# A change to a kernel

A Trainium2 kernel in raw Bass. Each change is traced through the code before it is run; then its result is given, and at the end why.

## The inputs

From the reference program:

~~~python
D_MODEL = 1024
BATCH = 1
SEQ = 512
DEPTH = 1
HEAD_DIM = 64
ROPE_DIM = HEAD_DIM // 4
ROPE_THETA = 500000.0
Q_BLOCK = 128
EPS = 1e-6
NEG_INF = -1e30
FORCED_SCORE = 1e6
NSA_HEADS = 8
NSA_KV_HEADS = 2
NSA_GROUP = NSA_HEADS // NSA_KV_HEADS
CMP_LEN = 32
CMP_STRIDE = 16
CMP_HIDDEN = 128
SLC_BLOCK = 64
SLC_TOPN = 8
WINDOW = 512
DSA_HEADS = 8
KV_LORA = 128
NOPE_DIM = HEAD_DIM - ROPE_DIM
IDX_HEADS = 8
IDX_DIM = 64
IDX_TOPK_MAX = 256
D_FF = ((8 * D_MODEL + 3 * 256 - 1) // (3 * 256)) * 256
IN_SPLITS = (NSA_HEADS * HEAD_DIM,) + (NSA_KV_HEADS * HEAD_DIM,) * 6 + (
    3 * NSA_HEADS, DSA_HEADS * HEAD_DIM, KV_LORA, ROPE_DIM, IDX_HEADS * IDX_DIM, IDX_DIM, IDX_HEADS)
IN_WIDTH = sum(IN_SPLITS)
CTX_LEN = 256
GRID_W = 64
N_MOD = 9
D_FF_2 = 2816
M_HEADS = 4
M_HD = 128
M_W = M_HEADS * M_HD
CONV_W = 3
CHUNK = 128
POOL_WINDOWS = (2, 4, 8, 16)
POOL_GROUPS = len(POOL_WINDOWS)
POOL_W = 512
POOL_GW = POOL_W // POOL_GROUPS
MIX_W = M_W + POOL_W
def setup_inputs(seed=0):
    out = dict(first_inputs(seed))
    for name, value in second_inputs(seed + 1).items():
        if name != "x":
            out[name + "_2"] = value
    return out
def setup_inputs(seed=0):
    import zlib
    import numpy as np
    out = dict(_drawn_inputs(seed))
    spreads = {}
    factors = {'g_post_mix': 2.681,
     'g_post_ffn': 3.366,
     'cmp_b1': 49.474,
     'cmp_b2': 24.174,
     'g_kv_norm': 3.978,
     'conv_b_2': 4.337,
     'i_bias_2': 8.0,
     'head_norm_2': 18.969,
     'cmp_pe': 5.314,
     'pool_scale_2': 4.537}
    for name, (base, spread) in spreads.items():
        noise = np.random.default_rng([zlib.crc32(name.encode()), seed]).standard_normal(out[name].shape)
        drawn = base * np.exp(spread * noise) if base else spread * noise
        out[name] = __import__('jax').numpy.asarray(drawn.astype(out[name].dtype))
    for name, factor in factors.items():
        out[name] = (out[name] * factor).astype(out[name].dtype)
    return out
~~~

## The kernel

This version passes the check below. Parts that the changes do not touch are left out, as marked.

~~~python
import itertools
from contextlib import ExitStack
import numpy as np
import concourse.bass as bass
from concourse import mybir
F32 = mybir.dt.float32
ALU = mybir.AluOpType
ACT = mybir.ActivationFunctionType
AX = mybir.AxisListType
P = 128
D = 1024
KT = D // P
SEQ = 512
CTX = 256
TOK = CTX + SEQ
QT = SEQ // P
# ... lines 17 to 23 left out
MH = 4
CH = TOK // P
CC = CTX // P
# ... lines 27 to 62 left out
MODS_FIRST = 6
# ... lines 64 to 71 left out
LOG_EXP = "natural_log_exp_and_others"
# ... lines 73 to 81 left out
        self.sem, self.n = sem, 0
# ... lines 83 to 87 left out
    def __init__(self, sem, base=0):
        self.sem, self.base = sem, base
    def wait(self, eng, n):
        eng.wait_ge(self.sem, self.base + n)
    def close(self, n):
        self.base += n
def weight_items(A):
# ... lines 95 to 97 left out
    def block(name, w, a, b, width=None):
# ... lines 99 to 122 left out
    wi, wo = A["ffn_w_in_2"][0, 0], A["ffn_w_out_2"][0, 0]
# ... lines 124 to 171 left out
class Ring:
# ... lines 173 to 183 left out
        for i, (_, parts) in enumerate(self.items):
# ... lines 185 to 201 left out
    def left(self, sem, value):
# ... lines 203 to 210 left out
    K = Fields()
    with ExitStack() as ctx:
        def sb(name, shape, stack=ctx):
            return stack.enter_context(nc.sbuf_tensor(name, shape, F32))
        K.nc, K.A = nc, A
        K.ps = [ctx.enter_context(nc.psum_tensor(f"ps{i}", [P, 512], F32)) for i in range(8)]
        K.ring = Ring(nc, A, sb("ring", [P, RING, RW]))
        K.x = sb("x_res", [P, KT, TOK])
        K.h = sb("h_act", [P, KT, TOK])
        K.cst = sb("cst", [P, NCONST])
        K.ones = sb("ones", [P, P])
        K.eps = sb("eps", [P, 1])
        K.par = [sb(f"par{g}", [P, PCOL[g]]) for g in range(3)]
        K.cc1 = sb("cc1", [P, KT])
        K.cc2 = sb("cc2", [P, KT, 2])
        K.mod1 = sb("mod1", [P, 48])
        K.mod2 = sb("mod2", [P, 72, 2])
        K.coef = sb("coef", [P, 13, KT])
        K.sq = sb("sq", [P, 2, 512])
        K.tmp = sb("tmp", [P, 2, 512])
        K.rstd = sb("rstd", [P, 2, 512])
        K.folded = sb("mod_folded", [P, 2, 32])
        K.act = Steps(nc.alloc_semaphore("act_step"))
        K.dve = Steps(nc.alloc_semaphore("dve_step"))
        K.pool = Steps(nc.alloc_semaphore("pool_step"))
        K.sem = nc.alloc_semaphore
        K.sb = sb
        K.gate_w = K.cst[:, CONST["rot"][0]:CONST["rot"][1]]
        K.gates_in, K.row_mm = nc.alloc_semaphore("gates_in"), nc.alloc_semaphore("row_mm")
        K.mod_sum, K.mod_mm = nc.alloc_semaphore("mod_sum"), nc.alloc_semaphore("mod_mm")
        K.mods_summed = K.mods_turned = 0
        K.norm_sems = {n: Tally(nc.alloc_semaphore(f"norm_{n}")) for n in ("sq", "mm", "std", "tmp")}
        K.out_mm = nc.alloc_semaphore("out_mm")
        K.fast = {n: nc.alloc_semaphore(f"fast_{n}") for n in FAST_COUNTS}
        K.fast_base = {n: 0 for n in FAST_COUNTS}
        K.tail = {n: nc.alloc_semaphore(f"tail_{n}") for n in TAIL_SEMS}
        K.tail_base = {n: 0 for n in TAIL_SEMS}
        K.spill = nc.dram_tensor("x_spill", (P, KT, SEQ), F32, kind="Internal").ap()
        K.spilled, K.restored = nc.alloc_semaphore("x_spilled"), nc.alloc_semaphore("x_restored")
        K.c = lambda name: K.cst[:, CONST[name][0]:CONST[name][1]]
# ... lines 251 to 253 left out
        K.p = par
# ... lines 255 to 257 left out
def const(K, name, rows=P):
# ... lines 259 to 262 left out
        sem = K.sem
# ... lines 264 to 378 left out
def start_scalar(K, S, act):
    A = K.A
# ... lines 381 to 407 left out
        act.activation(S.unused[t], S.xr[t], ACT.Square, accum_out=S.ss[:, 0, t:t + 1]).then_inc(S.squared, 1)
# ... lines 409 to 448 left out
        last = pe.matmul(K.ps[6][:, P * t:P * t + P], K.ones[:, :], K.tmp[:, 0, P * t:P * t + P], start=True, stop=True)
# ... lines 450 to 460 left out
        last = pe.transpose(S.ctx_bank(k)[:, t * P:t * P + P], S.cr[t][:, k * P:k * P + P], const(K, "ident"))
    last.then_inc(S.turned, 1)
def start_sync(K, S, sp):
    A = K.A
# ... lines 465 to 477 left out
def modulation_vectors(K, name):
    kind, n = name
# ... lines 480 to 482 left out
def modulation_steps(K, dve, name, sums, folded=True):
# ... lines 484 to 527 left out
    for _ in modulation_steps(K, dve, name, lambda m, v: K.sq[:, m % 2, :], False):
# ... lines 529 to 534 left out
        last = pe.matmul(K.ps[7][0:1, :], K.cc1[:, k:k + 1], w[:, k, :], start=(k == 0), stop=(k == KT - 1))
# ... lines 536 to 540 left out
        last = pe.matmul(K.ps[7][:, c:c + 1], S.row[:, c * P:c * P + P], K.ones[0:1, 0:1], start=True, stop=True)
# ... lines 542 to 547 left out
        last = pe.matmul(K.ps[7][:, 4 * n + c:4 * n + c + 1], K.sq[:, m % 2, c * P:c * P + P], K.ones[:, 0:1], start=True,
                         stop=True)
# ... lines 550 to 570 left out
        last = dve.tensor_tensor(dst, src, b, ALU.add)
# ... lines 572 to 576 left out
        M = Fields()
        M.q = K.sb("q_t", [P, 4, SEQ], st)
        M.kv = K.sb("kv_t", [P, 4, SEQ], st)
        M.dq = K.sb("dq_t", [P, 4, SEQ], st)
        M.rows = K.sb("row_cols", [P, QT, NROWC], st)
        M.early = K.sb("latent_only", [P, 4, SEQ], st)
        M.cT = M.early[:, 0, :]
        M.kd = K.sb("dsa_k", [P, 4, SEQ], st)
        M.vd = K.sb("dsa_v", [P, QT, SEQ], st)
        M.sel = K.sb("picked", [P, QT, SEQ], st)
        M.kc = K.sb("kc_t", [P, NCMP], st)
        M.vc = K.sb("vc_rows", [P, 2, HD], st)
        M.b2v = K.sb("b2_rows", [NCMP, HD], st)
        M.gkv = K.sb("gkv_rows", [P, P], st)
        M.wuk = M.early[:, 1, :].rearrange("p (h e) -> p h e", h=HEADS)
        M.wuv = M.early[:, 2, :].rearrange("p (h e) -> p h e", h=HEADS)
        M.kr = M.early[0:ROPE, 3, :]
        M.small_in = K.sem("m1_small_in")
# ... lines 595 to 613 left out
        M.p = [K.sq[:, i, :] for i in range(2)] + [M.early[:, i, :] for i in range(4)]
        M.pt = [t[:, i, :] for t in (K.tmp, turned) for i in range(2)]
        M.stat = K.sb("soft_stat", [P, 6, 4], st)
        M.mod = K.sb("mod_half", [P, 2, 4, SEQ], st)
# ... lines 618 to 631 left out
def context_up(K, X, pe, f, columns=None, parts=(0, 1), ready=None):
# ... lines 633 to 652 left out
        last = pe.matmul(K.ps[7][:, CTX:2 * CTX], w[:, k, 1, a:a + P], K.h[:, k, 0:CTX], start=(k == 0),
                         stop=(k == KT - 1))
# ... lines 655 to 661 left out
def context_down(K, X, pe, d, columns=None):
# ... lines 663 to 674 left out
        last = pe.matmul(context_bank(K, d), w[:, f, :], X.hid_at(f), start=(f == 0), stop=(f == FT - 1))
# ... lines 676 to 708 left out
def project_1(K, M):
# ... lines 710 to 714 left out
    S = Start(K, M)
# ... lines 716 to 765 left out
    with nc.Block() as block:
# ... lines 767 to 844 left out
        def _(act):
            start_scalar(K, S, act)
            def apply(k):
                act.wait_ge(scaled, k + 1)
                h = K.h[:, k, 0:CTX]
                act.activation(h, h, ACT.Identity, bias=K.mod2[:, k, 1:2],
                               scale=K.coef[:, 7, k:k + 1]).then_inc(ctx_act, 1)
            act.wait_ge(S.ctx_kept, KT)
            act.wait_ge(S.diag, QT)
            start_scaled(K, S, act, 1)
            for k in range(2):
                act.activation(ctx_sq[k], K.x[:, k, 0:CTX], ACT.Square).then_inc(stat_sq, 1)
            for i, (item, j, dst, rows, rope) in enumerate(t_tiles):
                act.wait_ge(mm, i + 1)
                if rope and i >= 3:
                    act.wait_ge(roped, sum(t[4] for t in t_tiles[:i - 2]))
                act.activation(M.raw[0:rows, i % 3, :] if rope else dst, bank(i)[0:rows, :],
                               ACT.Copy).then_inc(rawd, 1)
                if i + 2 < STAT:
                    act.wait_ge(stat_mm, i + 1)
                    act.activation(ctx_sq[i % 2], K.x[:, i + 2, 0:CTX], ACT.Square).then_inc(stat_sq, 1)
                if i == STAT:
                    act.wait_ge(stat_mm, STAT)
                    act.activation(M.cstd[:, :], ctx_sum, ACT.Ln, bias=K.eps[:, 0:1], scale=1.0 / D).then_inc(ctx_act, 1)
                    act.wait_ge(ctx_act, 1)
                    act.activation(M.cstd[:, :], M.cstd[:, :], ACT.Exp, scale=-0.5).then_inc(stat, 1)
                if i == 15:
                    act.wait_ge(coefs, 3)
                if 15 <= i:
                    for k in range(3 * (i - 15), min(3 * (i - 15) + 3, KT)):
                        apply(k)
        @block.gpsimd
        def _(pool):
            pool.memset(M.vc[:, :, :], 0.0)
            pool.wait_ge(stat, 1)
            for k in range(KT):
                pool.tensor_tensor(K.h[:, k, 0:CTX], K.x[:, k, 0:CTX], M.cstd[:, :], ALU.mult).then_inc(scaled, 1)
        @block.vector
        def _(dve):
            start_vector(K, S, dve)
            steps = itertools.chain.from_iterable(early_steps(dve, n) for n in range(MODS_FIRST))
# ... lines 886 to 957 left out
def selector(K, M):
    nc = K.nc
    kk_in, sq, std, nrm, ct, ctk, kvm, kvk, sig = (K.sem(f"lc_{n}") for n in (
# ... lines 961 to 978 left out
    with ExitStack() as st, nc.Block() as block:
# ... lines 980 to 1084 left out
        def _(act):
# ... lines 1086 to 1108 left out
            for t in range(QT):
                act.activation(squares[:, t * P:t * P + P], M.rows[:, t, ROWC["dckv"][0]:ROWC["dckv"][1]], ACT.Square,
                               accum_out=M.ss[:, 0, t:t + 1]).then_inc(sq, 1)
            act.wait_ge(sq, QT)
            act.activation(M.ss[:, 1, :], M.ss[:, 0, :], ACT.Ln, bias=K.eps[:, 0:1], scale=1.0 / P).then_inc(sq, 1)
            act.wait_ge(sq, QT + 1)
            act.activation(M.ss[:, 1, :], M.ss[:, 1, :], ACT.Exp, scale=-0.5).then_inc(std, 1)
# ... lines 1116 to 1151 left out
            for half in range(2):
                act.dma_start(M.kd[64 * half:64 * half + ROPE, :, :],
                              M.kr[:, :].unsqueeze(1).broadcast_to([ROPE, 4, SEQ])).then_inc(kk_in, 16)
# ... lines 1155 to 1176 left out
        def _(pool):
            for i in range(2):
                pool.tensor_scalar(M.kk[:, i, 2, 0:32:2], K.p("cmp_pe", 16 * i, 16), 1.0, None,
                                   ALU.mult).then_inc(offset, 1)
            pool.wait_ge(K.spilled, 16)
            for f in range(3):
                context_product(K, M.X, pool, f)
            first, out = HEADS * (QT - 2), relu_out[0]
            n = first
            pool.wait_ge(acc, n)
            for u in range(first, first + HEADS // 2):
                pool.wait_ge(rel, u + 1)
                pool.tensor_scalar(relu_out[u % 8], relu_out[u % 8], weight_of(u), None, ALU.mult).then_inc(acc, 1)
                n += 1
                if u > first:
                    pool.wait_ge(acc, n)
                    pool.tensor_tensor(out, out, relu_out[u % 8], ALU.add).then_inc(acc, 1)
                    n += 1
            for f in range(3, CTX_SCORER):
                context_product(K, M.X, pool, f)
        @block.vector
        def _(dve):
# ... lines 1199 to 1225 left out
            def centre(r):
# ... lines 1227 to 1237 left out
                dve.tensor_tensor(pc, pc, mx.unsqueeze(2).broadcast_to([P, HEADS, NCMP]), ALU.subtract).then_inc(cen, 1)
            def divide(r):
# ... lines 1240 to 1248 left out
                dve.tensor_tensor(pc, pc, mx.unsqueeze(2).broadcast_to([P, HEADS, NCMP]), ALU.mult).then_inc(pr, 1)
# ... lines 1250 to 1278 left out
        def _(sp):
            for i in range(2):
                for g in range(2):
                    src = M.kv[64 * g:64 * g + 64, i, :]
                    sp.dma_start(M.kk[0:64, i, g, :], src).then_inc(kk_in, 16)
                    sp.dma_start(M.kk[64:128, i, g, 0:SEQ - 1], src[:, 1:SEQ]).then_inc(kk_in, 16)
            for n, i in enumerate((0, 0, 1)):
                sp.dma_start(w2[:, n, :], K.A["cmp_w2"][0, i]).then_inc(w2in, 16)
            K.ring.load_ahead(sp)
            sp.wait_ge(kk_in, 16 * 10)
def attention(K, M):
    nc = K.nc
    qk, mxd, ex, pd, tr, ptk, pv, ok = (K.sem(f"at_{n}") for n in (
# ... lines 1292 to 1317 left out
    def late_steps(dve, j):
# ... lines 1319 to 1323 left out
        for k in range(KT):
# ... lines 1325 to 1335 left out
            if kk == 3:
                half_done.append((K.dve.sem, K.dve.n))
            yield
        yield from modulation_fold(K, dve, m, 1, late_sums)
    with nc.Block() as block:
        @block.tensor
        def _(pe):
            def scores(i):
# ... lines 1344 to 1346 left out
                for half in range(2):
                    q, k, _ = operands(i, half)
                    pe.matmul(K.ps[half][:, 0:(r + 1) * P], q, k[:, 0:(r + 1) * P], start=True,
                              stop=True).then_inc(qk, 1)
            def turn(i):
# ... lines 1352 to 1377 left out
            columns = {f: ("ada", 4 + j) for j, f in enumerate((12, 15, 18, 20))}
# ... lines 1379 to 1396 left out
        def _(dve):
            def maximum(i, half):
# ... lines 1399 to 1401 left out
                dve.wait_ge(qk, u + 1)
# ... lines 1403 to 1419 left out
            steps = itertools.chain.from_iterable(late_steps(dve, j) for j in range(8))
# ... lines 1421 to 1471 left out
        def _(sp):
            ada = K.A["w_ada"][0].rearrange("(k p) n -> p k n", p=P)
            def late(j):
                for half in range(2):
                    if j:
                        sp.wait_ge(*half_done[2 * (j - 1) + half])
                    sp.dma_start(M.mod[:, half], ada[:, 4 * half:4 * half + 4, 512 * (4 + j):512 * (5 + j)]).then_inc(
                        late_in[half].sem, 16)
            late(0)
            K.ring.load_ahead(sp, ("ctx_up", 7))
            late(1)
            K.ring.load_ahead(sp, ("ctx_up", 8))
            late(2)
            K.ring.load_ahead(sp, ("ctx_up", 10))
            late(3)
            K.ring.load_ahead(sp, ("ctx_down", 0))
            late(4)
            K.ring.load_ahead(sp, ("ctx_down", 2))
            late(5)
            K.ring.load_ahead(sp, ("ctx_down", 4))
            late(6)
            K.ring.load_ahead(sp, ("ctx_down", 6))
            late(7)
            K.ring.load_ahead(sp)
            sp.wait_ge(X.down, KT)
            sp.dma_start(K.x[:, :, CTX:TOK], K.spill).then_inc(K.restored, 16)
# ... lines 1498 to 1507 left out
    both = min(max(first, MODS_BOTH), end)
# ... lines 1509 to 1525 left out
class Tail:
    def __init__(self, K, y, pieces, gain, squares=None, scale=None, shift=None):
# ... lines 1528 to 1530 left out
        self.last = [i for i, piece in enumerate(pieces) if piece[3] == "sum"]
        self.first_squares = len(NEW_PIECES) + (2 if pieces is OUT_PIECES else 0)
        self.s = {n: Tally(K.tail[n], K.tail_base[n]) for n in TAIL_SEMS}
        counts = dict(squared=len(pieces), scaled=len(pieces), added=len(self.adds), y_sum=2, y_root=2, turned=4, x_new=6)
# ... lines 1535 to 1540 left out
NEW_PIECES = ((0, 4), (4, 6), (6, KT))
# ... lines 1542 to 1546 left out
def y_square(K, T, act, i, src):
    S = T.s
    k, a, b, kind = T.pieces[i]
# ... lines 1550 to 1554 left out
        before = [j for j in range(i) if j % 2 == i % 2 and T.pieces[j][3] == "add"]
# ... lines 1556 to 1559 left out
def y_add(K, T, dve, i):
    S = T.s
    k, a, b, kind = T.pieces[i]
# ... lines 1563 to 1566 left out
    dve.tensor_tensor(acc, acc, K.sq[:, i % 2, a:b], ALU.add).then_inc(S["added"].sem, 1)
def y_sum(K, T, pe, t):
    S, i = T.s, T.last[t]
# ... lines 1570 to 1576 left out
    for _ in range(n):
        pe.matmul(K.ps[bank][:, 0:P], K.ones[:, :], K.ones[:, :], start=True, stop=True)
def y_root(K, T, act, t):
# ... lines 1580 to 1582 left out
    act.activation(r, r, ACT.Exp, scale=-0.5).then_inc(T.s["y_root"].sem, 1)
def x_update(K, T, dve, t):
    S = T.s
# ... lines 1586 to 1607 left out
def x_fold(K, T, dve):
    sq, n = T.squares[0], len(NEW_PIECES)
    T.s["x_sq"].wait(dve, n)
    dve.tensor_tensor(sq[:, 0:4, :], sq[:, 0:4, :], sq[:, 4:KT, :], ALU.add).then_inc(T.s["x_sq"].sem, 1)
    T.s["x_sq"].wait(dve, n + 1)
    dve.tensor_tensor(sq[:, 0:2, :], sq[:, 0:2, :], sq[:, 2:4, :], ALU.add).then_inc(T.s["x_sq"].sem, 1)
# ... lines 1614 to 1618 left out
def x_root(K, T, act, t):
# ... lines 1620 to 1622 left out
    act.activation(r, r, ACT.Exp, scale=-0.5).then_inc(T.s["x_root"].sem, 1)
# ... lines 1624 to 1639 left out
    x_normed(K, T, dve, 0)
    x_update(K, T, dve, 1)
    x_normed(K, T, dve, 1)
# ... lines 1643 to 1649 stand in the diff
    return O
def out_fields(K, name, call, W, gain, scale, shift, banks, begun=0, context=False):
    O = out_products(Fields(), name, banks, begun)
    O.context = context
    O.mm = Tally(K.out_mm, call * len(OUT_PIECES))
    flat = W.hid[:, :, :, :].rearrange("p a f n -> p (a f n)")
    y = flat[:, 0:KT * SEQ].rearrange("p (k n) -> p k n", k=KT)
    O.T = Tail(K, lambda k0, k1, a, b: y[:, k0:k1, a:b], OUT_PIECES, gain, W.squares, scale, shift)
    if context:
        O.sq, O.sums, O.log, O.rstd_done, O.scaled, O.done = (K.sem(f"po_{n}") for n in (
            "sq", "sums", "log", "rstd", "scaled", "coefs"))
        O.total, O.rstd = K.ps[4][:, 0:CTX], W.side[:, 0:CTX]
        O.squares, O.z = ([W.side[:, CTX * i:CTX * i + CTX] for i in at] for at in ((1, 2), (3, 4)))
    return O
def out_piece(K, O, pe, i, ks, last=False):
    d, a, b, _ = OUT_PIECES[i]
    w = K.ring.take(pe, (O.name, d // 4)).rearrange("p (k n) -> p k n", k=KT)
    for k in ks:
        ins = pe.matmul(K.ps[O.banks[i]][:, 0:b - a], w[:, k, (d % 4) * P:(d % 4) * P + P],
                        K.h[:, k, CTX + a:CTX + b], start=(k == O.first(i)), stop=(last and k == ks[-1]),
                        skip_group_check=True)
    return ins
def out_tensor(K, O, pe):
    for i in range(len(OUT_PIECES)):
        if i >= 3:
            O.T.s["scaled"].wait(pe, i - 2)
        out_piece(K, O, pe, i, range(4) if i < O.begun else range(KT), True).then_inc(O.mm.sem, 1)
        if i in (KT + 3, 2 * KT - 1):
            K.ring.left(O.mm.sem, O.mm.base + i + 1)
        if O.context and i < 4:
            for k in (2 * i, 2 * i + 1):
                pe.wait_ge(O.sq, k + 1)
# ... lines 1682 to 1687 left out
def out_scalar(K, O, act):
    def squares(*ks):
        for k in ks:
            if k >= 2:
                act.wait_ge(O.sums, k - 1)
            act.activation(O.squares[k % 2], K.h[:, k, 0:CTX], ACT.Square).then_inc(O.sq, 1)
# ... lines 1694 to 1697 left out
    for i, (d, a, b, _) in enumerate(OUT_PIECES):
# ... lines 1699 to 1702 left out
        if O.context and i == 3:
# ... lines 1704 to 1706 left out
            act.activation(O.rstd, O.rstd, ACT.Exp, scale=-0.5).then_inc(O.rstd_done, 1)
# ... lines 1708 to 1809 left out
def fast_tensor(K, F, pe):
# ... lines 1811 to 1845 left out
    for f in range(FT):
# ... lines 1847 to 1887 left out
        if F.context and f == FT - 4:
            N = K.norm_sems
            for k in range(KT):
                if k % 4 == 0:
                    N["sq"].wait(pe, k // 4 + 1)
# ... lines 1893 to 2020 left out
def fast_scalar(K, F, act):
# ... lines 2022 to 2046 left out
    for u in range(UNITS):
# ... lines 2048 to 2050 left out
        if u == FT:
            act.preload_act_table_set(LOG_EXP)
            if F.context:
# ... lines 2054 to 2057 left out
                act.activation(r, r, ACT.Exp, scale=-0.5).then_inc(N["std"].sem, 1)
        S["c11"].wait(act, u + 1)
        if u < FT:
# ... lines 2061 to 2065 left out
            if F.context and u == FT - 6:
                act.wait_ge(K.mod_mm, MODS_START + 8 + MODS_FFN[1][-1] + 1)
                for i, dst in enumerate((K.sq, K.tmp)):
                    act.activation(dst[:, :, :].rearrange("p a (c n) -> p (a c) n", n=CTX),
                                   K.x[:, 4 * i:4 * i + 4, 0:CTX], ACT.Square).then_inc(N["sq"].sem, 1)
# ... lines 2071 to 2090 left out
def fast_vector(K, F, dve):
    S, T, N = F.S, F.T, K.norm_sems
    steps = iter(())
# ... lines 2094 to 2106 left out
    for u in range(UNITS):
# ... lines 2108 to 2148 left out
        if 0 <= c < len(F.late) and u % 2 == F.call:
            steps = modulation_steps(K, dve, ("mod", F.late[c]), late)
# ... lines 2151 to 2206 left out
            def _(pe):
                out_tensor(K, O, pe)
                fast_tensor(K, F0, pe)
                fast_tail_tensor(K, F0, pe)
                fast_tensor(K, F1, pe)
                x_sum(K, F1.T, pe, 0, 0)
                x_sum(K, F1.T, pe, 0, 1)
                y_sum(K, F1.T, pe, 1)
                pe.wait_ge(K.gates_in, 32)
                value_rows(K, pe, 0, *value_banks(K, 0))
                x_sum(K, F1.T, pe, 1, 0)
                x_sum(K, F1.T, pe, 1, 1)
                value_rows(K, pe, 1, *value_banks(K, 1))
                F1.T.s["h"].wait(pe, KT)
                value_rows(K, pe, CC, *value_banks(K, CC))
            @block.scalar
            def _(act):
                out_scalar(K, O, act)
                fast_scalar(K, F0, act)
                tail_scalar(K, F0.T, act)
                fast_scalar(K, F1, act)
                tail_scalar(K, F1.T, act)
                x_square(K, F1.T, act, 1)
                x_root(K, F1.T, act, 1)
                h_scaled(K, F1.T, act, 1, range(KT))
            @block.gpsimd
            def _(pool):
                fast_gpsimd(K, F0, pool)
                fast_gpsimd(K, F1, pool)
            @block.vector
            def _(dve):
                out_vector(K, O, dve)
                fast_vector(K, F0, dve)
                tail_vector(K, F0.T, dve)
                fast_vector(K, F1, dve)
                tail_vector(K, F1.T, dve)
            @block.sync
            def _(sp):
                w2, n = K.A["w_in_2"][0][D - P:D, :], 512 - V_LAST
                sp.dma_start(K.gate_w[:, 0:n], w2[:, M_V + V_LAST:M_V + 512]).then_inc(K.gates_in, 16)
                sp.dma_start(K.gate_w[:, n:P], w2[:, M_G:M_POOL]).then_inc(K.gates_in, 16)
                K.ring.load_ahead(sp, "o")
DIRS = {0: list(range(CH)), 1: [c for c in range(CC)][::-1] + [c for c in range(CC, CH)][::-1]}
def stage_mixer_2(K, out):
    with ExitStack() as st:
# ... lines 2252 to 2263 left out
        M.chunk_rows = K.nc.dram_tensor("m_chunk_rows", (2, QT, MH, P), F32, kind="Internal").ap()
        bc = K.sb("m_bc", [64 + MH, 2, CH, P], st)
        M.bc = [bc[32 * i:32 * i + MH] for i in range(3)]
        M.spent = K.cst[:, CONST["cos"][0]:CONST["causal"][1]]
        with ExitStack() as st2:
            M.gr = K.sb("gate_rows", [P, CH, 16], st2)
# ... lines 2270 to 2272 left out
def mix_inputs(K, M, st):
    nc, A = K.nc, K.A
# ... lines 2275 to 2280 stand in the diff
    one = K.sb("g_one", [MH, P], st)
    mi = K.sb("g_m", [MH, 2, CH + 1], st)
    g = M.kr[0:MH].rearrange("p c h d -> p (c h d)").rearrange("p (k t) -> p k t", k=4)
    ln = M.spent[0:MH, :].rearrange("p (d t) -> p d t", d=2)
    b, wk = ln, ln
    cm = g[:, 2:4, :]
    wq = [K.rstd[:, i, :].rearrange("p (h e) -> p h e", h=MH) for i in range(2)]
    cu = [t[:, :, :].rearrange("p a b -> p (a b)")[:, 0:TOK] for t in (K.sq, K.tmp)]
# ... lines 2289 to 2292 left out
    with nc.Block() as block:
        @block.tensor
        def _(pe):
            def turn(c):
                pe.wait_ge(rk, 2 * c + (2 if c < CC else 1))
# ... lines 2298 to 2311 left out
            for j in range(MH):
                latents, context = u_banks(j)
                if j == 1:
                    pe.wait_ge(g0, CH)
                if j >= 2:
                    pe.wait_ge(tile_kept, j - 1)
                for k in range(KT):
                    wt = w[:, k, j * P:j * P + P]
# ... lines 2320 to 2345 left out
            last.then_inc(tb, 1)
            pe.wait_ge(q_in, 32)
            pe.wait_ge(tile_kept, MH)
            for i in range(2 * MH):
                h = i // 2
                pe.wait_ge(sl, h + 1)
                if i >= 2:
                    pe.wait_ge(qk, i - 1)
# ... lines 2354 to 2362 left out
            last.then_inc(tb, 1)
            for c in range(CH):
                if c >= 2:
                    pe.wait_ge(qk, 2 * MH + c - 1)
# ... lines 2367 to 2371 left out
        def _(act):
# ... lines 2373 to 2378 left out
            act.wait_ge(g0, CH + 1)
# ... lines 2380 to 2400 left out
            for i in range(2 * MH):
                act.wait_ge(qm, i + 1)
                h = i // 2
                act.activation((M.q if i % 2 == 0 else M.k)[:, h, :], K.ps[i % 2][:, :], ACT.Copy,
                               scale=1.0 if i % 2 == 0 else P ** -0.5).then_inc(qk, 1)
            act.wait_ge(tb, 1)
            for c in range(CH):
# ... lines 2408 to 2418 stand in the diff
                pool.wait_ge(tile_kept, MH + j + 1)
                pool.tensor_scalar(M.o[:, j, :], M.o[:, j, :], K.p("head_norm_2", j, 1), None, ALU.mult)
        @block.vector
        def _(dve):
# ... lines 2423 to 2446 left out
            dve.wait_ge(g0, CH)
# ... lines 2448 to 2487 left out
            dve.wait_ge(tb, 1)
# ... lines 2489 to 2491 left out
        def _(sp):
            for i, src in enumerate((A["i_bias_2"], A["f_bias_2"])):
                sp.dma_start(bias[:, i, :], src[0].rearrange("d h -> h d"),
                             allow_slow_non_contiguous=True).then_inc(w_in, 16)
            for i, src in enumerate((A["w_q_2"], A["w_k_2"])):
                sp.dma_start(wq[i], src[0].rearrange("h d e -> d h e")).then_inc(q_in, 16)
            K.ring.load_ahead(sp)
            sp.wait_ge(chunks, 1)
            for d in range(2):
                sp.dma_start(M.chunk_rows[d].rearrange("c h t -> h c t"), M.bc[0][:, d, CC:CH, :]).then_inc(M.spread_out, 16)
            sp.wait_ge(M.spread_out, 32)
            rows = M.chunk_rows.rearrange("d c h t -> (d c h t)").unsqueeze(0)
            sp.dma_start(M.spread[:, :, :, :, :].rearrange("p d c h t -> p (d c h t)"),
                         rows.broadcast_to([P, 2 * QT * MH * P])).then_inc(M.spread_in, 16)
def box_rows(g, c):
    lo = 2 ** g
    hi = lo - 1
    return max(2 * c - hi, 0), min(2 * c + 2 + lo, SEQ // 64)
# ... lines 2510 to 2516 stand in the diff
        K.fast_base[spent] += counts[n]
    for n, spent in (("kept", "turned"), ("fill", "x_sq")):
        sem[n] = Tally(K.tail[spent], K.tail_base[spent])
        K.tail_base[spent] += QT + 8
    steps = [(d, DIRS[d][n], n) for n in range(CH) for d in range(2)]
# ... lines 2522 to 2528 stand in the diff
    def pair_bank(first, h):
        return K.ps[first + h // 2][:, (h % 2) * (P + 1):(h % 2 + 1) * (P + 1)]
# ... lines 2531 to 2537 stand in the diff
        C = [K.sb(f"m_state{d}", [P, MH, P + 1], st) for d in range(2)]
# ... lines 2539 to 2545 stand in the diff
        rows = lambda c: K.x[:, 2 * c:2 * c + 2, 0:CTX]
        mixed = [K.rstd[:, i, :] for i in range(2)]
        token = lambda c: slice((c - CC) * P, (c - CC) * P + P)
        with nc.Block() as block:
            @block.tensor
            def _(pe):
# ... lines 2552 to 2577 left out
                def turn(i):
                    sem["t"].wait(pe, i + 1)
                    for h in range(MH):
                        last = pe.transpose(K.ps[turn_bank[i]][:, h * P:h * P + P], heads(K.sq[:, i % 2, :])[:, h, :],
                                            const(K, "ident"))
                    last.then_inc(sem["turn"].sem, 1)
                o = u = 0
                state = {0: 1, 1: 2}
                for s, (d, c, n) in enumerate(steps):
                    at = state[d]
                    fill(s)
# ... lines 2589 to 2598 stand in the diff
                            last = pe.matmul(pair_bank(5, h), wk[u % 2][:, h, :], M.v[:, c, h, :], start=True, stop=True)
                        last.then_inc(sem["u"].sem, 1)
                        u += 1
                        state[d] = 2 + u
                    if c >= CC:
                        if o == 0:
                            sem["qkk"].wait(pe, QT)
                        else:
                            sem["wi"].wait(pe, o)
                        sem["st"].wait(pe, at)
                        for h in range(MH):
                            last = pe.matmul(pair_bank(1, h), M.q[:, h, token(c)], C[d][:, h, :], start=True, stop=True)
                        last.then_inc(sem["inter"].sem, 1)
                        if o:
# ... lines 2613 to 2619 stand in the diff
                            turn(0)
                O = out_products(Fields(), "out2", OUT2_BANKS, OUT2_BEGUN)
# ... lines 2622 to 2632 stand in the diff
            @block.scalar
            def _(act):
                def weights(o):
                    d, c, n = outs[o]
                    sem["w"].wait(act, o + 1)
                    for h in range(MH):
                        last = act.activation(w(o)[:, h, :], w(o)[:, h, :], ACT.Exp,
                                              bias=M.rw[:, d, c, 0, h:h + 1])
                    last.then_inc(sem["e1"].sem, 1)
                def inter(o):
# ... lines 2643 to 2649 stand in the diff
                    last.then_inc(sem["wi"].sem, 1)
                def kept(s):
                    sem["fill"].wait(act, s + 1)
# ... lines 2653 to 2655 left out
                    else:
                        g, half = divmod(s - QT, 2)
                        if half == 0:
                            act.activation(mixed[g % 2], K.ps[7][:, :], ACT.Copy).then_inc(sem["kept"].sem, 1)
                        else:
# ... lines 2661 to 2668 stand in the diff
                    sem["sq"].wait(act, i + 1)
                    K.act.link(act, act.activation(hs[:, i, 1, :], hs[:, i, 0, :], ACT.Ln, bias=K.eps[:, 0:1],
# ... lines 2671 to 2705 stand in the diff
                    if o == 0:
                        dve.wait_ge(M.spread_in, 16)
                    dve.tensor_tensor(w(o), w(o), tri, ALU.add).then_inc(sem["w"].sem, 1)
                def scaled(i):
                    sem["sd"].wait(dve, i + 1)
                    if i >= 2:
                        sem["turn"].wait(dve, i - 1)
                    r = hs[:, i, 1, :].unsqueeze(2).broadcast_to([P, MH, P])
                    dve.tensor_tensor(heads(K.sq[:, i % 2, :]), H(left[i]), r, ALU.mult).then_inc(sem["t"].sem, 1)
                def finish(i):
                    sem["turn"].wait(dve, i + 1)
# ... lines 2717 to 2719 left out
                def total(o):
                    d, c, n = outs[o]
                    t, (den, r) = tot[:, o % 2], (inv[:, o % 2, i, :] for i in range(2))
                    sem["nd"].wait(dve, o + 1)
                    sem["wi"].wait(dve, o + 1)
# ... lines 2725 to 2727 left out
                    last.then_inc(sem["tot"].sem, 1)
                    sem["tot"].wait(dve, o + 1)
                    link(dve.scalar_tensor_tensor(den, t[:, :, P], -1.0, t[:, :, P], ALU.mult, ALU.max))
                    link(dve.tensor_tensor(den, den, M.tc[:, d, c - CC, 1, :], ALU.max))
                    link(dve.reciprocal(r, den))
                    if c not in seen:
                        seen.add(c)
                        dve.tensor_tensor(H(c), t[:, :, 0:P], r.unsqueeze(2).broadcast_to([P, MH, P]),
# ... lines 2736 to 2759 stand in the diff
                        if u >= 2:
                            sem["st"].wait(dve, 2 + u - 1)
                        for h in range(MH):
                            last = dve.scalar_tensor_tensor(
                                C[d][:, h, :], C[d][:, h, :], M.oldc[:, h, d * CH + c:d * CH + c + 1], pair_bank(5, h),
# ... lines 2765 to 2767 left out
                    if c >= CC:
# ... lines 2769 to 2779 left out
            def _(sp):
                sp.dma_start(pw, K.A["pool_w_2"][0].rearrange("g c d -> c g d")).then_inc(sem["pw_in"].sem, 16)
                K.ring.load_ahead(sp, ("up", 2, 0))
def stage_ffn_3(K, out):
    turned, kept, stored = Tally(K.h_by_act, 4), Tally(K.h_by_dve, 4), Tally(K.x_turned, 2 * KT)
    with ExitStack() as st:
# ... lines 2786 to 2790 left out
        with K.nc.Block() as block:
            @block.tensor
            def _(pe):
                def turn(t, half):
                    i = 2 * t + half
                    T = F.T.s["x_new"]
                    T.wait(pe, 3 * (t // 2) + (3 if half else 1))
                    if i >= 4:
                        kept.wait(pe, i - 3)
                    for k in range(4):
                        last = pe.transpose(K.ps[banks[i % 4]][:, k * P:k * P + P],
                                            K.x[:, 4 * half + k, CTX + t * P:CTX + t * P + P], const(K, "ident"))
                    last.then_inc(turned.sem, 1)
                out_tensor(K, O, pe)
                fast_tensor(K, F, pe)
                y_sum(K, F.T, pe, 1)
                for t in range(QT):
                    turn(t, 0)
                    turn(t, 1)
            @block.scalar
            def _(act):
                out_scalar(K, O, act)
                fast_scalar(K, F, act)
                y_root(K, F.T, act, 1)
                for i in range(2 * QT):
                    turned.wait(act, i + 1)
                    act.activation(o[:, i // 2, 512 * (i % 2):512 * (i % 2) + 512], K.ps[banks[i % 4]][:, :],
                                   ACT.Copy).then_inc(kept.sem, 1)
            @block.gpsimd
            def _(pool):
                fast_gpsimd(K, F, pool)
            @block.vector
            def _(dve):
                out_vector(K, O, dve)
                fast_vector(K, F, dve)
                x_update(K, F.T, dve, 1)
            @block.sync
            def _(sp):
                K.ring.load_ahead(sp)
                for t in range(QT):
                    kept.wait(sp, 2 * t + 2)
                    sp.dma_start(out[0, t * P:t * P + P, :], o[:, t, :]).then_inc(stored.sem, 16)
                stored.wait(sp, 16 * QT)
# ... lines 2834 to 2884 left out
def kernel(**inputs):
# ... lines 2886 to 2890 left out
    A = {name[3:]: nc.dram_tensor(name, a.shape, mybir.dt.from_np(a.dtype), kind="ExternalInput").ap()
# ... lines 2892 to 2896 left out
~~~

## The check

Each version is built for the chip and then run in the instruction-level simulator with its race detector on. The run must end, and the outputs must be finite and agree with the reference within bounds. A version can fail by a data race, a semaphore race, a deadlock, NaN or inf, wrong values, a read of memory that it has not written, or a refusal by the build. The simulator fills memory that was never written with NaN and refuses most reads of bytes that still belong to an earlier tile. The race detector takes semaphore waits and drains, with what follows from them, as order. Queue order serves between TensorE's matmuls and transposes, except in the row-tile case below; on another engine it does not order a compute instruction's write after an earlier compute instruction's read, whatever the distance. It also counts as data races, when nothing orders them, two engines on one PSUM bank and 32-partition quadrant, reads included; two matmuls from different row tiles of one tiling mode into one bank and quadrant; and two Pool instructions in which different Q7 cores both read or both write the same 16 partitions, the cores being counted from each operand's start partition. A wait on an engine's compute instruction covers its earlier compute instructions. Most reads of SBUF or PSUM bytes last written under another tensor's name are refused, padding included.

## Change 1, to the kernel above

~~~diff
--- before.py
+++ after.py
@@ -1643,7 +1643,7 @@
 OUT_PIECES = [(k, a, a + HALF, "set" if k == 0 else "add" if k < KT - 1 else "sum")
               for a in (0, HALF) for k in range(KT)]
 OUT1_BANKS = [(1, 2, 5)[i % 3] for i in range(len(OUT_PIECES))]
-OUT2_BANKS, OUT2_BEGUN = [7] + [(2, 4, 1)[i % 3] for i in range(len(OUT_PIECES) - 1)], 3
+OUT2_BANKS, OUT2_BEGUN = [7] + [(2, 4, 1)[i % 3] for i in range(len(OUT_PIECES) - 1)], 4
 def out_products(O, name, banks, begun):
     O.name, O.banks, O.begun = name, banks, begun
     O.first = lambda i: 4 if i < begun else 0
@@ -2275,6 +2275,7 @@
     rk, tr, g0, a1, chunks, tb = (K.sem(f"mi_{n}") for n in (
         "row_kept", "turn", "gate_rows", "gate_act", "gate_chunks", "back"))
     w_in, rmm = K.gates_in, K.row_mm
+    M.columns_turned = tb
     tile_mm, tile_kept, cv, sl, qm, qk, q_in = (K.sem(f"mi_{n}") for n in (
         "tile_mm", "tile_kept", "conv", "silu", "qk_mm", "qk_kept", "q_in"))
     bias = K.sb("g_bias", [MH, 2, 2], st)
@@ -2408,11 +2409,6 @@
                 act.wait_ge(qm, 2 * MH + c + 1)
                 act.activation(M.kr[:, c].rearrange("p h d -> p (h d)"), K.ps[2 + c % 2][:, :], ACT.Copy,
                                scale=P ** -0.5).then_inc(qk, 1)
-            act.preload_act_table_set(LOG_EXP)
-            act.wait_ge(tb, 2)
-            for kind in range(2):
-                act.activation(M.tc[:, :, :, kind, :],
-                               K.ps[4 + kind][:, 0:2 * QT * MH].rearrange("p (d c h) -> p d c h", d=2, c=QT), ACT.Exp)
         @block.gpsimd
         def _(pool):
             for j in range(MH):
@@ -2510,7 +2506,7 @@
 def mlstm(K, M):
     nc = K.nc
     sem = {n: Tally(K.sem(f"ml_{n}")) for n in ("pw_in",)}
-    counts = dict(qk=QT, qkk=QT, w=8, e1=8, s=8, inter=8, wi=8, tot=8, h=8, wk=10, u=10, sq=4, sd=4, t=4, turn=4,
+    counts = dict(qk=QT, qkk=QT, w=8, e1=8, s=8, inter=8, wi=8, columns=1, tot=8, h=4 + 4 * MH, wk=10, u=10, sq=4, sd=4, t=4, turn=4,
                   nd=8, st=12)
     for n, spent in zip(counts, FAST_COUNTS):
         sem[n] = Tally(K.fast[spent], K.fast_base[spent])
@@ -2522,7 +2518,10 @@
     outs = [(d, c, n) for d, c, n in steps if c >= CC]
     lead = len(steps) - len(outs)
     left = [4, 3, 5, 2]
-    left_done = {c: max(o for o, (_, e, _) in enumerate(outs) if e == c) + 1 for c in left}
+    written = [0]
+    for o, (_, c, _) in enumerate(outs):
+        written.append(written[-1] + (MH if c in [e for _, e, _ in outs[:o]] else 1))
+    left_done = {c: written[max(o for o, (_, e, _) in enumerate(outs) if e == c)] for c in left}
     turn_bank = [5, 6, 0, 3]
     flat = lambda t: t.rearrange("p h t -> p (h t)")
     heads = lambda t: t.rearrange("p (h t) -> p h t", h=MH)
@@ -2531,7 +2530,6 @@
     def pair_banks(first, half):
         return K.ps[first + half][:, 0:2 * (P + 1)].rearrange("p (h e) -> p h e", h=2)
     with ExitStack() as st:
-        work = K.sb("m_work", [P, 2, MH * P], st)
         tot = K.sb("m_total", [P, 2, MH, P + 1], st)
         inv = K.sb("m_inverse", [P, 2, 2, MH], st)
         hs = K.sb("m_norm", [P, 4, 2, MH], st)
@@ -2539,7 +2537,6 @@
         halves = lambda t: t.rearrange("p (a h) t -> p a h t", a=2)
         qk = lambda c: K.h[:, 2 * (c - CC):2 * (c - CC) + 2, 0:CTX].rearrange("p a (h t) -> p a h t", h=2)
         w = lambda o: M.spread[:, outs[o][0], outs[o][1] - CC]
-        s_ = [heads(work[:, i, :]) for i in range(2)]
         wk = [heads(M.spent[:, 512 * i:512 * i + 512]) for i in (1, 2)]
         H = lambda c: heads(M.k[:, c - CC, :])
         pw = heads(M.spent[:, 0:4 * P])
@@ -2589,10 +2586,12 @@
                     if s == 0:
                         for q in range(QT):
                             for h in range(MH):
-                                last = pe.matmul(K.ps[1 + q][:, h * P:h * P + P], M.k[:, h, q * P:q * P + P],
+                                last = pe.matmul(K.ps[q][:, h * P:h * P + P], M.k[:, h, q * P:q * P + P],
                                                  M.q[:, h, q * P:q * P + P], start=True, stop=True)
                             last.then_inc(sem["qk"].sem, 1)
                     if n < CH - 1:
+                        if u == 0:
+                            sem["columns"].wait(pe, 1)
                         sem["wk"].wait(pe, u + 1)
                         sem["st"].wait(pe, 2 + u)
                         for h in range(MH):
@@ -2613,7 +2612,7 @@
                             sem["tot"].wait(pe, o)
                         sem["s"].wait(pe, o + 1)
                         for h in range(MH):
-                            last = pe.matmul(pair_bank(3, h), s_[o % 2][:, h, :], M.v[:, c, h, :], start=True, stop=True)
+                            last = pe.matmul(pair_bank(3, h), w(o)[:, h, :], M.v[:, c, h, :], start=True, stop=True)
                         last.then_inc(sem["nd"].sem, 1)
                         o += 1
                         if o == len(outs) - 1:
@@ -2622,11 +2621,12 @@
                 sem["st"].wait(pe, 2 + u)
                 turn(1)
                 sem["kept"].wait(pe, QT + 8)
-                out_piece(K, O, pe, 0, (4, 5))
+                out_piece(K, O, pe, 0, range(4, KT))
                 turn(2)
-                out_piece(K, O, pe, 0, (6, 7))
+                sem["wi"].wait(pe, len(outs))
+                out_piece(K, O, pe, 1, range(4, KT))
+                out_piece(K, O, pe, 3, range(4, KT))
                 sem["tot"].wait(pe, len(outs))
-                out_piece(K, O, pe, 1, range(4, KT))
                 out_piece(K, O, pe, 2, (4, 5))
                 turn(3)
                 out_piece(K, O, pe, 2, (6, 7))
@@ -2643,7 +2643,7 @@
                     d, c, n = outs[o]
                     sem["inter"].wait(act, o + 1)
                     if o >= 2:
-                        sem["h"].wait(act, o - 1)
+                        sem["h"].wait(act, written[o - 1])
                     for h in range(MH):
                         last = act.activation(tot[:, o % 2, h, :], pair_bank(1, h), ACT.Copy,
                                               scale=M.tc[:, d, c - CC, 0, h:h + 1])
@@ -2661,8 +2661,8 @@
                             act.activation(K.h[:, MH + g, CTX:TOK], K.ps[7][:, :], ACT.Copy,
                                            scale=K.p("pool_scale_2", g, 1)).then_inc(sem["kept"].sem, 1)
                 def root(i):
-                    sem["h"].wait(act, left_done[left[i]])
                     for h in range(MH):
+                        sem["h"].wait(act, left_done[left[i]] + h + 1)
                         last = act.activation(K.tmp[:, i % 2, h * P:h * P + P], H(left[i])[:, h, :], ACT.Square,
                                               accum_out=hs[:, i, 0, h:h + 1])
                     last.then_inc(sem["sq"].sem, 1)
@@ -2671,35 +2671,37 @@
                                                    scale=1.0 / P))
                     act.activation(hs[:, i, 1, :], hs[:, i, 1, :], ACT.Exp, scale=-0.5).then_inc(sem["sd"].sem, 1)
                 act.preload_act_table_set(LOG_EXP)
+                act.wait_ge(M.columns_turned, 2)
+                for kind in range(2):
+                    last = act.activation(M.tc[:, :, :, kind, :],
+                                          K.ps[4 + kind][:, 0:2 * QT * MH].rearrange("p (d c h) -> p d c h", d=2, c=QT),
+                                          ACT.Exp)
+                last.then_inc(sem["columns"].sem, 1)
                 for s in range(lead):
-                    if s == lead - 1:
-                        weights(0)
+                    weights(2 * s)
+                    weights(2 * s + 1)
                     kept(s)
-                for o, (d, c, n) in enumerate(outs):
-                    if o + 1 < len(outs):
-                        weights(o + 1)
+                for o in range(len(outs)):
                     kept(lead + o)
                     inter(o)
                     if o >= 5:
                         root(o - 5)
                 root(3)
+            @block.gpsimd
+            def _(pool):
+                for u, (d, c) in enumerate((d, c) for d, c, n in steps if n < CH - 1):
+                    if u >= 2:
+                        sem["u"].wait(pool, u - 1)
+                    wt = M.rw[:, d, c, 1, :].unsqueeze(2).broadcast_to([P, MH, P])
+                    pool.tensor_tensor(wk[u % 2], M.kr[:, c], wt, ALU.mult).then_inc(sem["wk"].sem, 1)
             @block.vector
             def _(dve):
                 link = lambda ins: K.dve.link(dve, ins)
-                updates = [(d, c) for d, c, n in steps if n < CH - 1]
-                def keys(u):
-                    if u < len(updates):
-                        d, c = updates[u]
-                        if u >= 2:
-                            sem["u"].wait(dve, u - 1)
-                        wt = M.rw[:, d, c, 1, :].unsqueeze(2).broadcast_to([P, MH, P])
-                        dve.tensor_tensor(wk[u % 2], M.kr[:, c], wt, ALU.mult).then_inc(sem["wk"].sem, 1)
-                keys(0)
                 for d in range(2):
                     dve.memset(C[d][:, :, :], 0.0).then_inc(sem["st"].sem, 1)
                 for c in range(QT):
                     sem["qk"].wait(dve, c + 1)
-                    dve.tensor_copy(qk(CC + c), halves(heads(K.ps[1 + c][:, :]))).then_inc(sem["qkk"].sem, 1)
+                    dve.tensor_copy(qk(CC + c), halves(heads(K.ps[c][:, :]))).then_inc(sem["qkk"].sem, 1)
                 def gate_sum(o):
                     d, c, n = outs[o]
                     tri = const(K, "tri_f" if d == 0 else "tri_b").unsqueeze(1).broadcast_to([P, MH, P])
@@ -2736,24 +2738,25 @@
                                           ALU.mult).then_inc(sem["h"].sem, 1)
                     else:
                         for h in range(MH):
-                            last = dve.scalar_tensor_tensor(H(c)[:, h, :], t[:, h, 0:P], r[:, h:h + 1], H(c)[:, h, :],
-                                                            ALU.mult, ALU.add)
-                        last.then_inc(sem["h"].sem, 1)
+                            dve.scalar_tensor_tensor(H(c)[:, h, :], t[:, h, 0:P], r[:, h:h + 1], H(c)[:, h, :], ALU.mult,
+                                                     ALU.add).then_inc(sem["h"].sem, 1)
+                def weighted(o):
+                    sem["e1"].wait(dve, o + 1)
+                    t = halves(w(o))
+                    dve.tensor_tensor(t, qk(outs[o][1]), t, ALU.mult).then_inc(sem["s"].sem, 1)
                 o = u = 0
+                gate_sum(0)
+                gate_sum(1)
                 for s, (d, c, n) in enumerate(steps):
-                    if s == lead - 1:
-                        gate_sum(0)
-                    if c >= CC:
-                        if o == 0:
-                            sem["qkk"].wait(dve, QT)
-                        if o >= 2:
-                            sem["nd"].wait(dve, o - 1)
-                        sem["e1"].wait(dve, o + 1)
-                        dve.tensor_tensor(halves(s_[o % 2]), qk(c), halves(w(o)), ALU.mult).then_inc(sem["s"].sem, 1)
-                        if o + 1 < len(outs):
-                            gate_sum(o + 1)
+                    if 0 < s < lead:
+                        gate_sum(2 * s)
+                        gate_sum(2 * s + 1)
+                    if s == 0:
+                        sem["qkk"].wait(dve, QT)
+                    if s < lead:
+                        weighted(2 * s)
+                        weighted(2 * s + 1)
                     if n < CH - 1:
-                        keys(u + 1)
                         sem["u"].wait(dve, u + 1)
                         if c >= CC:
                             sem["inter"].wait(dve, o + 1)
~~~

### Trace

1. The diff, in order.
- `OUT2_BEGUN` 3→4: piece 3 (bank 1) also starts early.
- `M.columns_turned = tb` exports a semaphore.
- The two Exp activations from `K.ps[4]`, `K.ps[5]` to `M.tc` leave `mix_inputs`.
- `counts` gains `columns=1`; `h` becomes 4+4·4=20.
- `written` and a new `left_done`.
- `m_work` and `s_` are removed.
- QK products move from banks 1..4 to 0..3, and PE waits on `columns` at `u == 0`.
- nd matmuls read `w(o)`.
- The out pieces are reordered, with a `wi` wait.
- `inter` and `root` get new `h` waits.
- ACT computes the columns and runs all `weights` in the lead.
- Pool takes over `wk`.
- DVE: four `h` increments per second visit, `weighted(o)` in place, a new order.

2. Schedule numbers. CH=6, CC=2, 12 steps. The c of the outs runs 2,5,3,4,4,3,5,2, so there are 8 outs and `lead`=4. `written` = 0,1,2,3,4,8,12,16,20. `left_done` is 4→4, 3→8, 5→12, 2→16. `root(0)` waits for 5,6,7,8, which are the heads of out 4. `root(3)` waits for 17..20. The total of 20 equals `counts["h"]`, so the base advances correctly.

3. `inter(o)` rewrites `tot[:, o % 2]`, last read by `total(o-2)`. Its wait is `written[o-1]`: o=2 gives 1 (out 0 done), o=6 gives 8 (out 4, all four heads), o=7 gives 12. The reader is covered each time. `inv` is rewritten by `total(o)` after `sem["tot"].wait(dve, o + 1)`, on a later DVE instruction than the reads of out o-2, so that is ordered too.

4. Does moving the columns leave `M.tc` unordered? ACT waits `M.columns_turned` 2; in the old block the same wait was `act.wait_ge(tb, 2)`, and PE makes both printed `last.then_inc(tb, 1)`. PE waits `columns` 1 at its first update, s=0. `inter(o)` on ACT reads tc kind 0 after `sem["inter"].wait(act, o + 1)`, which PE increments later than its `columns` wait. DVE reads kind 1 after `nd`, likewise later. Even the same-engine read on ACT is carried by that chain.

5. Banks 4 and 5 while ACT reads them. PE's first write to bank 5 is update u=0, after the `columns` wait. Bank 4 is first written by nd of out 0 at s=4, later still. QK now uses 0..3, which is disjoint from 4 and 5; the old range 1..4 would have hit bank 4. Does `fill` use bank 0? The printed `kept` lines read only `K.ps[7]`; lines 2653-2655 and the body of `fill` are left out.

6. Reuse of banks 0..3. `inter` of out 0 (banks 1,2) waits `sem["qkk"].wait(pe, QT)`, which covers all four DVE copies. nd in banks 3,4 follows. Turn(2) in bank 0 is far later. No unordered reader remains.

7. `w(o)` in place: DVE adds tri (`w`), ACT Exp waits `w` o+1 and gives `e1`, DVE `weighted` waits `e1` o+1 and gives `s`, PE waits `s` o+1. Nobody writes w(o) afterwards, so the removed `nd` wait, which guarded `s_`, has nothing left to guard. `weighted` reads `qk(c)` after `sem["qkk"].wait(dve, QT)` at s=0. The `spread_in` wait is in `gate_sum(0)`, DVE's first touch of spread.

8. Deadlock in the lead. DVE: C memsets, QK copies, gate sums 0 and 1, `weighted(0)`. The copies need PE's QK after `fill(0)`; ACT's columns need only the old block. ACT weights(0),(1) need w 1,2, which come after the QK copies, and PE does not need e1 to get there. PE at s=0 waits `wk` 1 (Pool, no wait), `st` 2 and `columns` 1. DVE at s=0 then waits u 1. At s=1 ACT weights(2) needs w 3, given by DVE after u 1; PE's update at s=0 does not depend on `kept(0)`. ACT `kept(0)` precedes weights(2), so a `fill(1)` waiting for it is served. At s=3 outs 6 and 7 are handled the same way. From out 0 on, ACT does `kept(4)`, `inter(0)`; the old loop had the same order, with weights in front. No cycle in the printed lines.

9. Pool: `wk[u % 2]` = `M.spent` columns 512.., SBUF, with operands `M.kr` and `M.rw`, both SBUF; no PSUM, so it is legal under the Trainium skill's PSUM page, which bars GpSimd from PSUM. All operands span 128 partitions, so each core keeps its own 16. From u=2 it waits u-1, when PE has finished reading that slot. The order of (d,c) over n<5 gives 10 updates, the same as PE's. `pw` lies in columns 0..511.

10. Out pieces. Banks run 7,2,4,1. Piece 0 waits `kept` 12. Pieces 1 and 3 (banks 2 and 1) were last read by ACT `inter(7)`, which `wi` 8 covers. Piece 2 (bank 4) and turn(3) (bank 3) stand after `tot` 8. turn(2) before the `wi` wait needs root(2), which ACT runs after inter(7), so no cycle. `O.first(3)` = 4 gives start=True at k=4; `out_tensor` then runs range(4) for i=3 if stage 3 passes the same constant (its line is left out). Bank 1 is next written by piece 6, which waits `scaled` 4.

11. `counts` now has 18 names zipped with `FAST_COUNTS`. If `FAST_COUNTS` held only 17, `st` would be dropped and `sem["st"]` would raise at build. Its length is left out; `kept` and `fill` borrowing tail semaphores hints that spare names are few. Nothing printed proves a shortage.

12. Root: four Squares with four h waits, then one `sq` increment on the last, as counted (sq=4). The DVE scalar ops write different heads of `H(c)`. Their read of the first visit's H is ordered by the self-wait on `tot`. Removing `m_work` (4 KiB per partition) only frees space.

13. Weighing: no printed line shows a fault. The riskiest new access is PE writing bank 5 while ACT still reads the columns there; `sem["columns"].wait(pe, 1)` closes it. Among what remains unseen are the length of `FAST_COUNTS` (a build failure), whether `fill` touches bank 0 (a race) and whether stage 3 passes the same begun constant (wrong values). The forecast is that the version will pass.

Verdict before the run: it passes the check (chance of passing: 75 in 100).

### Result

The version passed the check. It also gave the right result on a Trainium2 chip.

## Why change 1 passed

A near version failed with a data race:

~~~text
PsumBankConflict: PSUM bank conflict (core 0): PE WRITE(ps5) and the earlier Activation READ(ps5) both use PSUM bank 5, partitions 0-31, and nothing orders them: the earlier instruction is Activation instruction #784 and engine PE is only synchronized with Activation instructions through #782.
Prior Instruction I-12163 : ACT Activation out=[dt.float32@m_tcol_set+4:[[64, 128], [8, 8], [1, 4]]] in=[dt.float32@ps5_set:[[512, 128], [1, 32]], 0, 1, 0] func=ActivationFunctionType.Exp 
[cut]
~~~

From that version to this one:

~~~diff
--- before.py
+++ after.py
@@ -2507,5 +2507,5 @@
     nc = K.nc
     sem = {n: Tally(K.sem(f"ml_{n}")) for n in ("pw_in",)}
-    counts = dict(qk=QT, qkk=QT, w=8, e1=8, s=8, inter=8, wi=8, tot=8, h=4 + 4 * MH, wk=10, u=10, sq=4, sd=4, t=4, turn=4,
+    counts = dict(qk=QT, qkk=QT, w=8, e1=8, s=8, inter=8, wi=8, columns=1, tot=8, h=4 + 4 * MH, wk=10, u=10, sq=4, sd=4, t=4, turn=4,
                   nd=8, st=12)
     for n, spent in zip(counts, FAST_COUNTS):
@@ -2591,4 +2591,6 @@
                             last.then_inc(sem["qk"].sem, 1)
                     if n < CH - 1:
+                        if u == 0:
+                            sem["columns"].wait(pe, 1)
                         sem["wk"].wait(pe, u + 1)
                         sem["st"].wait(pe, 2 + u)
@@ -2672,7 +2674,8 @@
                 act.wait_ge(M.columns_turned, 2)
                 for kind in range(2):
-                    act.activation(M.tc[:, :, :, kind, :],
-                                   K.ps[4 + kind][:, 0:2 * QT * MH].rearrange("p (d c h) -> p d c h", d=2, c=QT),
-                                   ACT.Exp)
+                    last = act.activation(M.tc[:, :, :, kind, :],
+                                          K.ps[4 + kind][:, 0:2 * QT * MH].rearrange("p (d c h) -> p d c h", d=2, c=QT),
+                                          ACT.Exp)
+                last.then_inc(sem["columns"].sem, 1)
                 for s in range(lead):
                     weights(2 * s)
~~~

The easiest place to break was PSUM bank 5. The change moves the two column Exps out of `mix_inputs` into the `mlstm` block. There ACT reads `K.ps[4 + kind]` while PE's first update writes `pair_bank(5, h)`, that is banks 5 and 6.

Before that update PE otherwise waits on `sem["wk"]`, raised by Pool, and `sem["st"]`, raised by DVE. Neither says that ACT has finished its reads. The passing version attaches `last.then_inc(sem["columns"].sem, 1)` to the second Exp. PE waits with `sem["columns"].wait(pe, 1)` when `u == 0`. A wait on that Exp covers the earlier one, so bank 4 is protected as well.

The near version lacked the count, the increment and the wait. Its message names a PE write to `ps5` and the earlier ACT Exp #784, with PE synchronized only through #782. The output `m_tcol_set+4` fits `kind` 1. The PE instruction is not printed; it is likely the first update matmul.

The deciding rule is that two engines on one bank and 32-partition quadrant must be ordered. It is stated by the check and the message, and by the Trainium skill's PSUM page, where a collision raises an error. The near version on a chip: not run.

The trace in hindsight. The forecast was right. Steps 4, 5 and 13 decided it: they name ACT's read of bank 5 against PE's update and close it with the `columns` wait, the very line the near version lacks. Step 11 counted 18 names and left the length of `FAST_COUNTS` open; since the version builds and uses `sem["st"]`, the last name, at least 18 names are there. Step 5 left `fill` open, its body being left out; the pass shows no unordered use of bank 0 in this run. Step 10 rested on the left-out stage 3 line for the begun count, and the correct values settle that the pieces are finished consistently. Step 8 found no cycle in the printed lines, and the run ended.

To carry over. When PSUM reads move from one block into a later one, check every engine's first write to those banks there, and every other engine's first read, for a wait that follows from the moved reads; waits on other engines' semaphores may not cover them.
